# A change to a kernel

A Trainium2 kernel in raw Bass. Each change is traced through the code before it is run; then its result is given, and at the end why.

## The inputs

From the reference program:

~~~python
D_MODEL = 1024
BATCH = 1
SEQ = 256
DEPTH = 2
GRID_W = 64
CTX_LEN = 256
HEAD_DIM = 64
NORM_EPS = 1e-6
POOL_WIDTH = D_MODEL // 4
POOL_WINDOWS = (2, 4, 8, 16)
POOL_GROUP = POOL_WIDTH // 4
GLA_WIDTH = D_MODEL // 4
GLA_DK = 64
GLA_DV = 64
GLA_HEADS = GLA_WIDTH // GLA_DV
GLA_GATE_RANK = 16
GLA_GATE_NORM = 16.0
GLA_CHUNK = 64
ATTN_WIDTH = D_MODEL // 2
ATTN_Q_HEADS = ATTN_WIDTH // HEAD_DIM
ATTN_KV_HEADS = ATTN_Q_HEADS // 4
ATTN_KV_WIDTH = ATTN_KV_HEADS * HEAD_DIM
Q_BLOCK = 128
ROPE_THETA = 10000.0
MLP_HIDDEN = 4 * D_MODEL
IN_SIZES = (POOL_WIDTH,
            GLA_HEADS * GLA_DK, GLA_HEADS * GLA_DK,
            GLA_WIDTH, GLA_WIDTH,
            GLA_GATE_RANK, GLA_GATE_RANK,
            ATTN_WIDTH, ATTN_KV_WIDTH, ATTN_KV_WIDTH)
IN_WIDTH = sum(IN_SIZES)
MIX_WIDTH = POOL_WIDTH + GLA_WIDTH + ATTN_WIDTH
N_MIXERS = 2
RMS_EPS = 1e-6
L2_EPS = 1e-6
GDN_HEADS = 8
GDN_DK = 128
GDN_DV = 128
GDN_CONV = 4
GDN_CHUNK = 64
N_DIL_GROUPS = 3
def setup_inputs(seed=0):
    out = dict(first_inputs(seed))
    for name, value in second_inputs(seed + 1).items():
        if name != "x":
            out[name + "_2"] = value
    return out
def setup_inputs(seed=0):
    import zlib
    import numpy as np
    out = dict(_drawn_inputs(seed))
    spreads = {}
    factors = {'g_mix': 2.881,
     'b_gate': 7.24,
     'g_gla': 7.588,
     'g_q': 8.0,
     'g_k': 8.0,
     'norm_mix_2': 4.828,
     'norm_ffn_2': 5.134,
     'gdn_norm_w_2': 8.0,
     'dil_q_norm_2': 23.267,
     'dil_k_norm_2': 21.939}
    for name, (base, spread) in spreads.items():
        noise = np.random.default_rng([zlib.crc32(name.encode()), seed]).standard_normal(out[name].shape)
        drawn = base * np.exp(spread * noise) if base else spread * noise
        out[name] = __import__('jax').numpy.asarray(drawn.astype(out[name].dtype))
    for name, factor in factors.items():
        out[name] = (out[name] * factor).astype(out[name].dtype)
    return out
~~~

## The kernel

This version passes the check below. Parts that the changes do not touch are left out, as marked.

~~~python
from collections import deque
from contextlib import ExitStack
import numpy as np
import concourse.bass as bass
from concourse import mybir
F32 = mybir.dt.float32
F32R = mybir.dt.float32r
U8 = mybir.dt.uint8
ALU = mybir.AluOpType
ACT = mybir.ActivationFunctionType
AX = mybir.AxisListType
D = 1024
UW = 2080
HID = 4096
FFH = 2816
EPS = 1e-6
NRAW = 3
NW = 2
LEVELS = (1, 2, 4, 8, 16, 32, 64)
NEG = 1.0e30
class Queue:
    def __init__(self, sem):
        self.sem = sem
        self.count = 0
        self.prog = []
        self.seen = {}
    def wait(self, *tokens):
        for t in tokens:
            if t is None:
                continue
            s, v = t
            if self.seen.get(s, 0) < v:
                self.seen[s] = v
                self.prog.append((0, s, v))
    def op(self, fn, *tokens, inc=True):
        self.wait(*tokens)
        if inc:
            self.count += 1
        self.prog.append((1, fn, inc))
        return (self.sem, self.count) if inc else None
    def dma(self, sem, uses, fn, *tokens):
        self.wait(*tokens)
        self.prog.append((2, fn, sem))
        return (sem, 16 * uses)
    def emit(self, eng, sems):
        for kind, a, b in self.prog:
            if kind == 0:
                eng.wait_ge(sems[a], b)
            elif kind == 1:
                ins = a(eng)
                if b:
                    ins.then_inc(sems[self.sem], 1)
            else:
                a(eng).then_inc(sems[b], 16)
class Bank:
    def __init__(self, ap):
        self.ap = ap
        self.w = ()
class Pool:
    def __init__(self, aps):
        self.free = deque(Bank(a) for a in aps)
    def get(self):
        return self.free.popleft()
    def put(self, b, *tokens):
        b.w = tokens
        self.free.append(b)
def merge(*gens):
    live = [[0.0, 1.0 / n, g] for g, n in gens]
    while live:
        x = min(live, key=lambda y: y[0])
        x[0] += x[1]
        if next(x[2], live) is live:
            live = [y for y in live if y is not x]
def chain(*gens):
    for g in gens:
        yield from g
def program(nc, A, out):
    ctx = ExitStack()
    with ctx:
        def sb(name, n, dt=F32):
            return ctx.enter_context(nc.sbuf_tensor(name, [128, n], dt))
        def here():
            return -(-nc.sbuf_base // 32) * 32
        def alias(name, n, dt, offset):
            return nc.alloc_sbuf_tensor_at(name, [128, n], dt, offset=offset)
        sems = {}
        def sem(name):
            sems[name] = ctx.enter_context(nc.semaphore(name))
            return name
        PE, AC, DV, GP, SP = [Queue(sem(n)) for n in ("pe", "act", "dve", "gps", "sp")]
        ar0 = here()
        AR = sb("AR", 15360)
# ... lines 93 to 95 left out
        TH = sb("TH", 4096, F32R)
        TL = sb("TL", 4096, F32R)
        X2 = alias("X2", 2048, F32, th0 + 4 * 2048), alias("X3", 2048, F32, th0 + 4 * 6144)
        CF = sb("CF", 2304)
        MU = sb("MU", 1024, U8)
        PMD = sb("PMD", 2048)
        RAW = sb("RAW", NRAW * 2048)
        whi0 = here()
        WHI = sb("WHI", NW * 2048, F32R)
        wlo0 = here()
        WLO = sb("WLO", NW * 2048, F32R)
        XR = sb("XR", 4096)
        XN = sb("XN", 2048)
        JK = sb("JK", 256)
        R8 = sb("R8", 1536)
        SM = sb("SM", 1744)
        banks = Pool([ctx.enter_context(nc.psum_tensor(f"ps{i}", [128, 512], F32))[:, :] for i in range(8)])
        XRt = XR[:, :].rearrange("p (t d) -> p t d", t=4)
        XNb = Pool([XN[:, 0:1024], XN[:, 1024:2048]])
        def cf(i, n=128):
            return CF[:, 128 * i:128 * i + n]
        IDN, TRIF, TRIB, SSUF, SPRE, ONE16, MSKT, MSKN = [cf(i) for i in range(8)]
        LM = CF[:, 1024:1920].rearrange("p (l n) -> p l n", l=7)
        ROPE = CF[:, 1920:2048].rearrange("p (t c r i) -> p t c r i", t=2, c=2, r=2)
        at = [0]
        def small(n):
            a = at[0]
            at[0] += n
            assert at[0] <= 1744
            return SM[:, a:a + n]
        NH = small(32)
        VC = small(68)
        BMC = small(96)
        CWC = small(96)
        SC2 = small(16).rearrange("p (k s) -> p k s", k=8)
        MODC = small(192).rearrange("p (l s j k) -> p l s j k", l=2, s=2, j=6)
        GS = small(64).rearrange("p (l s j k) -> p l s j k", l=2, s=2, j=2)
        GQK = small(256).rearrange("p (l a d) -> p l a d", l=2, a=2)
        GGLA = small(128).rearrange("p (l d) -> p l d", l=2)
        GNW = small(128)
        DQK = small(128).rearrange("p (a d) -> p a d", a=2)
        ALD = small(16)
        WP = small(256).rearrange("p (l a d) -> p l a d", l=2, a=2)
        stat = Pool([small(32) for _ in range(8)])
        ecol = small(8)
        RT = R8[:, 0:512]
        WG = R8[:, 512:1536].rearrange("p (l n) -> p l n", l=2)
        ROWS = R8[64:66, 0:1024]
        def mm(o, l, r, st, sp, *w, inc=False):
            return PE.op(lambda e: e.matmul(o, l, r, start=st, stop=sp), *w, inc=inc)
        def mm3(o, lh, ll, rh, rl, st, sp, *w, inc=False):
            mm(o, lh, rh, st, False, *w)
            mm(o, lh, rl, False, False)
            return mm(o, ll, rh, False, sp, inc=inc)
        def tr(o, i, *w, inc=False):
            p = i.shape[0]
            q = i.base_partition() if callable(i.base_partition) else i.base_partition
            return PE.op(lambda e: e.transpose(o, i, IDN[q:q + p, q:q + p]), *w, inc=inc)
        def act(o, i, f, *w, **k):
            return AC.op(lambda e: e.activation(o, i, f, **k), *w)
        def cp(q, o, i, *w):
            if q is AC:
                return AC.op(lambda e: e.activation(o, i, ACT.Copy), *w)
            return q.op(lambda e: e.tensor_copy(o, i), *w)
        flip = [0]
        def evac(o, i, *w):
            flip[0] ^= 1
            return cp(AC if flip[0] else DV, o, i, *w)
        def tt(q, o, a, b, op, *w):
            return q.op(lambda e: e.tensor_tensor(o, a, b, op), *w)
        def ts(q, o, a, s1, s2, op0, op1, *w):
            if s2 is None:
                return q.op(lambda e: e.tensor_scalar(o, a, s1, None, op0), *w)
            return q.op(lambda e: e.tensor_scalar(o, a, s1, s2, op0, op1), *w)
        def stt(o, a, s, b, op0, op1, *w):
            return DV.op(lambda e: e.scalar_tensor_tensor(o, a, s, b, op0, op1), *w)
        def red(o, i, op, *w, **k):
            return DV.op(lambda e: e.tensor_reduce(o, i, AX.X, op, **k), *w)
        def recip(o, i, *w):
            return DV.op(lambda e: e.reciprocal(o, i), *w)
        def last(ap, n):
            return ap.unsqueeze(len(ap.shape)).broadcast_to(list(ap.shape) + [n])
        def mid(ap, n):
            return ap.unsqueeze(1).broadcast_to([ap.shape[0], n] + list(ap.shape[1:]))
        def halves(hi, lo, src, *w):
            t = act(hi, src, ACT.Copy, *w)
            return tt(DV, lo, src, hi.bitcast(F32), ALU.subtract, t)
        once = [0]
        def load(o, i, q=SP, *w):
            once[0] += 1
            return q.dma(sem(f"ld{once[0]}"), 1, lambda e: e.dma_start(o, i), *w)
# ... lines 187 to 190 left out
        specs = []
        def plan(name, idx, k0, nk, c0, n, split=True):
            specs.append((name, idx, k0, nk, c0, n, split))
        def plan_tok(name, idx, k, c0, n):
            for k0 in range(0, k, 4):
                plan(name, idx, k0, min(4, k - k0), c0, n)
        def plan_mod(l, c0, c1):
            for ch in range(c0, c1):
                for k0 in (0, 4):
                    plan("w_mod", l, k0, 4, 512 * ch, 512, False)
        IN = [(1312, 512), (1824, 256), (0, 512), (512, 512), (1024, 288)]
        plan_mod(0, 0, 4)
        for l in range(2):
            for c0, n in IN:
                plan_tok("w_in", l, 8, c0, n)
            if l == 0:
                plan_mod(0, 4, 12)
                plan_mod(1, 0, 12)
            for c in range(2):
                plan_tok("w_out", l, 8, 512 * c, 512)
            per = 8 if l == 0 else 16
            for hc in range(32 // per):
                for c in range(per // 2):
                    plan("w_up", l, 0, 8, 128 * per * hc + 256 * c, 256)
                for c in range(2):
                    for k0 in range(0, per, 4):
                        plan("w_down", l, per * hc + k0, 4, 512 * c, 512)
        def plan_ffn(l):
            for c in range(11):
                plan("ffn_w_in_2", l, 0, 8, 256 * c, 256)
                plan("ffn_w_in_2", l, 0, 8, FFH + 256 * c, 256)
            for c in range(2):
                plan_tok("ffn_w_out_2", l, 22, 512 * c, 512)
        plan("gdn_w_in_2", 0, 0, 8, 4096, 16)
        for c in (4, 5, 6, 7, 0, 1, 2, 3, 8, 9, 10, 11):
# ... lines 226 to 245 left out
        def fetch():
            while nxt[0] < len(specs) and raws.free:
                sp = specs[nxt[0]]
                nxt[0] += 1
                name, idx, k0, nk, c0, n, _ = sp
                s = raws.get()
                s.uses += 1
                o = s.ap[:, 0:nk * n].rearrange("p (k n) -> p k n", k=nk)
                i = A[name][idx][128 * k0:128 * (k0 + nk), c0:c0 + n].rearrange("(k p) n -> p k n", p=128)
                tok = SP.dma(s.sem, s.uses, lambda e, o=o, i=i: e.dma_start(o, i), *s.w)
                loaded.append((sp, s, tok))
        def split():
# ... lines 258 to 272 left out
            ready.append((sp, p, v[0], v[1], (th, toks[-1])))
        def take(name, idx, k0, c0):
            fetch()
            while not ready:
                split()
            if loaded and len(ready) < 2 and (not loaded[0][0][6] or pairs.free):
                split()
            sp, holder, hi, lo, toks = ready.popleft()
            assert (sp[0], sp[1], sp[2], sp[4]) == (name, idx, k0, c0), (sp, name, idx, k0, c0)
            return holder, hi, lo, toks
        def done_with(holder, t):
            if isinstance(holder.ap, tuple):
                pairs.put(holder, t)
            else:
                raws.put(holder, t)
                fetch()
# ... lines 289 to 292 left out
        def rows(dst, src):
            small_loads.append(load(dst, src, AC))
        v_ap = CF[0:96, 2048:2304].rearrange("p (a n) -> p a n", a=2)
        vr = v_ap[:, 0, :]
        CWR = JK[0:96, 0:128]
# ... lines 298 to 331 left out
        SPC = VC[:, 64:68].rearrange("p (l k) -> p l k", l=2)
# ... lines 333 to 335 left out
        def vector_columns():
            b = banks.get()
            tr(b.ap[:, 0:68], vr[0:68, :], t_cf, *small_loads, *b.w)
            tr(b.ap[:, 128:224], v_ap[0:96, 1, :])
            t = tr(b.ap[:, 256:352], CWR, inc=True)
            cp(DV, VC, b.ap[:, 0:68], t)
            cp(DV, BMC, b.ap[:, 128:224])
            cols.append(cp(DV, CWC, b.ap[:, 256:352]))
            banks.put(b, cols[0])
        def rstd(ssap, n, inv, *w):
            t = ts(GP, ssap, ssap, inv, EPS, ALU.mult, ALU.add, *w)
            return tt(GP, ssap, ssap, NH[:, 0:n], ALU.pow, t, t_nh)
        def rms_rows(src, *w):
            xb, s = XNb.get(), stat.get()
            t = act(xb.ap, src, ACT.Square, *xb.w, *s.w, *w, accum_out=s.ap[:, 0:1])
            return xb, s, rstd(s.ap[:, 0:1], 1, 1.0 / D, t)
        class Turner:
            def __init__(self, nt, g, sh):
                self.g, self.sh = g, sh
                self.hi, self.lo = [x[:, 0:8 * nt].rearrange("p (k t) -> p k t", k=8) for x in (TH, TL)]
                self.wait, self.tok = deque(), {}
            def push(self, src, ti, w, wT):
                if len(self.wait) == 2:
                    self.turn()
                xb, s, t = rms_rows(src, *w)
                t = ts(DV, xb.ap, src, s.ap[:, 0:1], None, ALU.mult, None, t)
                stat.put(s, t)
                self.wait.append((xb, ti, t, wT))
            def turn(self):
                xb, ti, t, wT = self.wait.popleft()
                g, sh = self.g(ti), self.sh(ti)
                toks = []
                for hf in range(2):
# ... lines 369 to 384 left out
                    v = xb.ap[:, 512 * hf:512 * hf + 512].rearrange("p (k t) -> p k t", k=4)
                    ks = slice(4 * hf, 4 * hf + 4)
                    cs = slice(128 * ti, 128 * ti + 128)
                    toks.append(halves(self.hi[:, ks, cs], self.lo[:, ks, cs], v, te, *wT))
                XNb.put(xb, *toks)
                self.tok[ti] = toks
            def flush(self):
                while self.wait:
                    self.turn()
            def all(self):
                return [x for y in self.tok.values() for x in y]
        later = deque()
        def run_later(keep=0):
            while len(later) > keep:
                later.popleft()()
        def gemm_rows(name, idx, k0, nk, c0, n, tiles, lhs, use, w):
            bs = {ti: banks.get() for ti in tiles}
            for ka in range(k0, k0 + nk, 4):
                m = min(4, k0 + nk - ka)
                h, wh, wl, tok = take(name, idx, ka, c0)
                for ti in tiles:
                    for k in range(m):
                        kk = ka - k0 + k
                        lh, ll = lhs(kk, ti)
                        t = mm3(bs[ti].ap[:, 0:n], lh, ll, wh[:, k, :], wl[:, k, :], kk == 0, kk == nk - 1, *tok, *w(kk, ti),
                                *bs[ti].w, inc=(k == m - 1))
                    if ka + 4 >= k0 + nk:
                        if ti == tiles[-1]:
                            done_with(h, t)
                        run_later(1)
                        banks.put(bs[ti], *use(ti, bs[ti].ap[:, 0:n], t))
                    elif ti == tiles[-1]:
                        done_with(h, t)
            return t
        def rows_of(tn):
            return lambda k, ti: (tn.hi[:, k, 128 * ti:128 * ti + 128], tn.lo[:, k, 128 * ti:128 * ti + 128])
        def gemm_cols(name, idx, c0, tn, t0, nt, w):
            h, wh, wl, tok = take(name, idx, 0, c0)
            res = []
            b = None
            for f in range(2):
                if nt == 512 or f == 0:
                    b = banks.get()
                o = b.ap[:, 0:512] if nt == 512 else b.ap[:, 256 * f:256 * f + 256]
                for k in range(8):
                    t = mm3(o, wh[:, k, 128 * f:128 * f + 128], wl[:, k, 128 * f:128 * f + 128],
# ... lines 431 to 435 left out
        UV = AR[:, 0:1024].rearrange("p (t n) -> p t n", t=4)
        UG = AR[:, 1024:2048].rearrange("p (t n) -> p t n", t=4)
        UA = AR[:, 2048:2560].rearrange("p (t n) -> p t n", t=4)
        UK = AR[:, 2560:3072].rearrange("p (t n) -> p t n", t=2)
        QT = AR[:, 3072:5120].rearrange("p (a t) -> p a t", a=4)
        KT = AR[:, 5120:5632]
        GQT = AR[:, 5632:6656].rearrange("p (a t) -> p a t", a=2)
        GKT = AR[:, 6656:7680].rearrange("p (a t) -> p a t", a=2)
        PUf = AR[:, 7680:8704]
        PU = PUf.rearrange("p (t n) -> p t n", t=4)
        BF = AR[:, 9728:10240]
        CB = AR[:, 10240:10752]
        AT = AR[:, 10752:11776]
        DD = AR[:, 11776:13824]
        GA = AR[:, 9728:11776].rearrange("p (s d) -> p s d", s=2)
        W2 = [alias("W2", 4096, F32, whi0), alias("W3", 4096, F32, wlo0)]
        BUFS = [(BF, CB, AT, AR[:, 9728:10752], DD),
# ... lines 453 to 458 left out
        rows_free = [(), ()]
        def modulation(l, c0, c1):
            toks = []
            def turned(ch, m, t):
                j, hf = ch // 2, ch % 2
                b = banks.get()
                for i in range(4):
                    tp = tr(b.ap[:, 2 * i:2 * i + 2], m[:, 128 * i:128 * i + 128], t, *b.w, t_id, inc=(i == 3))
                rows_free[hf] = (tp,)
                te = cp(DV, MODC[:, l, :, j, 4 * hf:4 * hf + 4], b.ap[:, 0:8].rearrange("p (k s) -> p s k", s=2), tp)
                banks.put(b, te)
                toks.append(te)
            before = None
            for ch in range(c0, c1):
                hf = ch % 2
                b = banks.get()
                for k0 in (0, 4):
                    h, v, _, tok = take("w_mod", l, k0, 512 * ch)
                    for k in range(4):
                        t = mm(b.ap[64:66, :], SC2[:, k0 + k, :], v[:, k, :], k0 + k == 0, k0 + k == 7, *tok, t_sc, *b.w,
                               inc=(k == 3))
                    done_with(h, t)
                m = ROWS[:, 512 * hf:512 * hf + 512]
                t = cp(AC, m, b.ap[64:66, :], t, *rows_free[hf])
                banks.put(b, t)
                if before:
                    turned(*before)
                before = (ch, m, t)
                yield
            turned(*before)
            yield
            if not cols:
                vector_columns()
            js = slice(c0 // 2, c1 // 2)
            for sq in range(2):
                t = tt(DV, MODC[:, l, sq, js], MODC[:, l, sq, js], BMv[:, l, js], ALU.add, *toks, cols[0])
            for j in range(2):
                if c0 <= 6 * j + 2 < c1:
                    for sq in range(2):
                        t = stt(GS[:, l, sq, j, :], MODC[:, l, sq, 3 * j + 1, :], 1.0, VCv[:, j, l, :], ALU.add, ALU.mult, t)
                    mod_done[l][j] = t
# ... lines 500 to 510 left out
                    toks.setdefault(sq, []).append(te)
            return toks
        xr_tok = {0: [t_ctx], 1: [t_ctx], 2: [t_x], 3: [t_x]}
        T_free = [[], [], [], []]
        ar_free = [t2, t_mu]
        s_free = ()
        def drive(g):
            for _ in g:
                pass
        drive(modulation(0, 0, 4))
        tn = Turner(512, lambda ti: GS[:, 0, ti // 2, 0, :], lambda ti: MODC[:, 0, ti // 2, 0, :])
        for ti in range(4):
            tn.push(XRt[:, ti, :], ti, [*xr_tok[ti], mod_done[0][0]], T_free[ti])
        tn.flush()
        for l in range(2):
            tiles = [0, 1, 2, 3]
            upd = [0, 1, 2, 3] if l == 0 else [2, 3]
            ST = Pool([AR[:, 13824 + 512 * i:14336 + 512 * i] for i in range(3)])
            PT = Pool([AR[:, 8704 + 512 * i:9216 + 512 * i] for i in range(2)])
            for p_ in (ST, PT):
                for x_ in p_.free:
                    x_.w = tuple(ar_free)
            lhs = rows_of(tn)
            wt = lambda k, ti: tn.tok[ti]
            q_tok, k_tok, av_tok = {}, {}, {}
            def normed(ps, nh, t, g, dst, src, ti, scale, outs, permute):
# ... lines 537 to 565 left out
                def turned():
                    b = banks.get()
                    m = nh // 2
                    for a in range(m):
                        tp = tr(b.ap[:, 128 * a:128 * a + 128], st.ap[:, 128 * a:128 * a + 128], t_, *b.w, inc=(a == m - 1))
                    ST.put(st, tp)
                    te = act(dst, b.ap[:, 0:128 * m].rearrange("p (a t) -> p a t", a=m), ACT.Copy, tp, *ar_free, scale=scale)
                    banks.put(b, te)
                    outs.append(te)
                later.append(turned)
                return (t_ps,)
            def use_aq(ti, ps, t):
                return normed(ps, 8, t, GQK[:, l, 0, :], QT[:, :, 128 * ti:128 * ti + 128], None, ti, 0.125,
                              q_tok.setdefault(ti, []), True)
            def use_akv(ti, ps, t):
                kd = KT[:, 128 * ti:128 * ti + 128].rearrange("p (a t) -> p a t", a=1)
                r = normed(ps[:, 0:128], 2, t, GQK[:, l, 1, :], kd, None, ti, 1.0, k_tok.setdefault(ti, []), False)
                av_tok[ti] = cp(DV, UA[:, ti, :], ps[:, 128:256], t, *ar_free)
                return (*r, av_tok[ti])
            p_tok, gq_tok, gk_tok, gv_tok, gg_tok, r_tok, uk_tok = {}, {}, {}, {}, {}, {}, {}
            def turn2(st, t, dst, scale, outs):
                def turned():
                    b = banks.get()
                    for a in range(2):
                        tp = tr(b.ap[:, 128 * a:128 * a + 128], st.ap[:, 128 * a:128 * a + 128], t, *b.w, inc=(a == 1))
                    ST.put(st, tp)
                    te = act(dst, b.ap[:, 0:256].rearrange("p (a t) -> p a t", a=2), ACT.Copy, tp, *ar_free, scale=scale)
                    banks.put(b, te)
                    outs.append(te)
                later.append(turned)
            def use_pq(ti, ps, t):
                p_tok[ti] = cp(AC, PU[:, ti, :], ps[:, 0:256], t, *ar_free)
                st = ST.get()
                t_ = cp(AC, st.ap[:, 0:256], ps[:, 256:512], *st.w)
                turn2(st, t_, GQT[:, :, 128 * ti:128 * ti + 128], 0.125, gq_tok.setdefault(ti, []))
                return (t_,)
            def use_kv(ti, ps, t):
                gv_tok[ti] = cp(DV, UV[:, ti, :], ps[:, 256:512], t, *ar_free)
                if ti < 2:
                    uk_tok[ti] = cp(DV, UK[:, ti, :], ps[:, 0:256])
                    gv_tok[ti] = uk_tok[ti]
                if ti in upd:
                    st = ST.get()
                    t_ = cp(DV, st.ap[:, 0:256], ps[:, 0:256], *st.w)
                    turn2(st, t_, GKT[:, :, 128 * ti:128 * ti + 128], 1.0, gk_tok.setdefault(ti, []))
                    return (t_,)
                return (gv_tok[ti],)
            def use_gr(ti, ps, t):
                st = ST.get()
                t_ = cp(AC, st.ap[:, 0:32], ps[:, 256:288], t, *st.w)
                if ti in upd:
                    t_ = act(UG[:, ti, :], ps[:, 0:256], ACT.Silu, *ar_free)
                    g4 = UG[:, ti, :].rearrange("p (h d) -> p h d", h=4)
                    gg_tok[ti] = tt(GP, g4, g4, mid(GGLA[:, l, :], 4), ALU.mult, t_, *small_loads)
                def turned():
                    b = banks.get()
                    tp = tr(b.ap[0:32, 0:128], st.ap[:, 0:32], t_, *b.w, inc=True)
                    ST.put(st, tp)
                    r_tok[ti] = cp(DV, RT[0:32, 128 * ti:128 * ti + 128], b.ap[0:32, 0:128], tp, *s_free)
                    banks.put(b, r_tok[ti])
                later.append(turned)
                return (t_,)
            gemm_rows("w_in", l, 0, 8, 1312, 512, upd, lhs, use_aq, wt)
            gemm_rows("w_in", l, 0, 8, 1824, 256, tiles, lhs, use_akv, wt)
            gemm_rows("w_in", l, 0, 8, 0, 512, upd, lhs, use_pq, wt)
            gemm_rows("w_in", l, 0, 8, 512, 512, tiles, lhs, use_kv, wt)
            t_in = gemm_rows("w_in", l, 0, 8, 1024, 288, tiles, lhs, use_gr, wt)
            run_later()
            PB = ST
            mix_tok, s_tok, pu_free = {0: [], 1: []}, [], []
            MH, ML = [x[:, :].rearrange("p (k t) -> p k t", k=8) for x in (TH, TL)]
            def pool_mixer():
                for sq in ((0, 1) if l == 0 else (1,)):
                    b = banks.get()
                    for g in range(4):
                        o = b.ap[64 * (g % 2):64 * (g % 2) + 64, 256 * (g // 2):256 * (g // 2) + 256]
                        for tin in range(2):
                            t = mm(o, PU[:, 2 * sq + tin, 64 * g:64 * g + 64], PMv[:, tin, g, :], tin == 0, tin == 1, t_pm,
                                   p_tok[2 * sq], p_tok[2 * sq + 1], *b.w, inc=(g == 3 and tin == 1))
                    pu_free.append(t)
                    mp = XNb.get()
                    te = evac(mp.ap[:, 0:512], b.ap, t, *mp.w)
                    banks.put(b, te)
                    yield
                    for hf in range(2):
                        b = banks.get()
                        p0 = 64 * hf
                        for a in range(2):
                            t = mm(b.ap[p0:p0 + 64, 256 * a:256 * a + 256], WP[p0:p0 + 64, l, a, :],
                                   mp.ap[p0:p0 + 64, 256 * a:256 * a + 256], True, True, te, *b.w, inc=(a == 1))
                        for a in range(2):
                            v = mp.ap[p0:p0 + 64, 512 + 256 * a:768 + 256 * a]
                            tm = ts(DV, v, b.ap[p0:p0 + 64, 256 * a:256 * a + 256], SPC[p0:p0 + 64, l, a:a + 1], None, ALU.mult,
                                    None, t, *mp.w)
                        banks.put(b, tm)
                        v = mp.ap[p0:p0 + 64, 512:1024].rearrange("p (a t) -> p a t", a=2)
                        cs = slice(256 * sq, 256 * sq + 256)
                        tm = halves(MH[p0:p0 + 64, 0:2, cs], ML[p0:p0 + 64, 0:2, cs], v, tm, t_in)
                        mix_tok[sq].append(tm)
                    XNb.put(mp, *mix_tok[sq])
                    yield
            def attention():
                units = [(sq, qt, h) for sq in ((0, 1) if l == 0 else (1,)) for qt in range(2) for h in range(8)]
                st = [dict() for _ in units]
                ob, sums = {}, {}
                AO = Pool([PUf[:, 0:512], PUf[:, 512:1024]])
                rows_ = deque()
                for step in range(len(units) + 5):
                    if step < len(units):
                        sq, qt, h = units[step]
                        u = st[step]
                        nk = 2 + 2 * sq
                        p0 = 64 * (h // 4)
                        ti = 2 * sq + qt
# ... lines 680 to 682 left out
                        b = banks.get()
                        w_ = [x for tj in range(nk) for x in k_tok[tj]] + q_tok[ti]
                        t = mm(b.ap[:, 0:128 * nk], QT[p0:p0 + 64, h % 4, 128 * ti:128 * ti + 128],
                               KT[p0:p0 + 64, 0:128 * nk], True, True, *w_, *b.w, inc=True)
                        t2 = red(s.ap[:, h:h + 1], b.ap[:, 0:128 * nk], ALU.max, t, *s.w, negate=True)
                        p = u["p"] = PB.get()
                        u["e"] = act(p.ap[:, 0:128 * nk], b.ap[:, 0:128 * nk], ACT.Exp, t2, *p.w, bias=s.ap[:, h:h + 1],
                                     accum_out=s.ap[:, 8 + h:9 + h])
# ... lines 691 to 706 left out
                    if 0 <= step - 3 < len(units):
                        u = st[step - 3]
                        sq, qt, h = units[step - 3]
                        nk = 2 + 2 * sq
                        ti = 2 * sq + qt
                        if h == 0:
# ... lines 713 to 715 left out
                        pt = u["pt"]
                        for i in range(nk):
                            t = mm(b.ap[:, 64 * h:64 * h + 64], pt.ap[:, 128 * i:128 * i + 128], UA[:, i, v0:v0 + 64],
                                   i == 0, i == nk - 1, u["t"], av_tok[i], *b.w, inc=(i == nk - 1))
                        PT.put(pt, t)
                        if h == 7:
                            s = sums[ti]
                            t_ = recip(s.ap[:, 16:24], s.ap[:, 8:16], u["e"])
                            ao = AO.get()
                            t_ = tt(DV, ao.ap.rearrange("p (h d) -> p h d", h=8), b.ap.rearrange("p (h d) -> p h d", h=8),
                                    last(s.ap[:, 16:24], 64), ALU.mult, t, t_, *ao.w, *pu_free)
                            stat.put(s, t_)
                            banks.put(b, t_)
                            rows_.append((step + 2, ti, ao, t_))
                        yield
                    if rows_ and rows_[0][0] <= step:
                        _, ti, ao, t_ = rows_.popleft()
                        b = banks.get()
                        for i in range(4):
                            tp = tr(b.ap[:, 128 * i:128 * i + 128], ao.ap[:, 128 * i:128 * i + 128], t_, *b.w, inc=(i == 3))
                        AO.put(ao, tp)
                        cs = slice(128 * ti, 128 * ti + 128)
                        tm = halves(MH[:, 4:8, cs], ML[:, 4:8, cs], b.ap.rearrange("p (k t) -> p k t", k=4), tp, t_in)
                        banks.put(b, tm)
                        mix_tok[ti // 2].append(tm)
                        yield
            def gla(sq, bufs, free):
                nonlocal s_free
                BF, CB, AT, ATC, DD = bufs
                g_free = (*ar_free, *free)
                ecol = ecols[sq]
                tl = (2 * sq, 2 * sq + 1)
                c0 = 256 * sq
                full = l == 0 or sq == 1
                LA = DD[:, 0:1024].rearrange("p (t n) -> p t n", t=2)
                EX = DD[:, 1024:2048].rearrange("p (t n) -> p t n", t=2)
# ... lines 752 to 784 left out
                if sq == 0:
                    KTL = AT.rearrange("p (t n) -> p t n", t=2)
# ... lines 787 to 873 left out
                QB = DD[:, 0:1024].rearrange("p (d a t) -> p d a t", d=2, a=2)
                KC = DD[:, 1024:1536].rearrange("p (a t) -> p a t", a=2)
                QI = DD[:, 1536:2048].rearrange("p (d a t) -> p d a t", d=2, a=2)
# ... lines 877 to 909 left out
                for i, ti in enumerate(tl):
# ... lines 911 to 943 left out
                    for a in range(2):
                        tp = tr(b.ap[:, 128 * a:128 * a + 128], xb.ap[:, 128 * a:128 * a + 128], t_, *b.w, inc=(a == 1))
                    XNb.put(xb, tp)
                    cs = slice(128 * ti, 128 * ti + 128)
                    tm = halves(MH[:, 2:4, cs], ML[:, 2:4, cs], b.ap[:, 0:256].rearrange("p (a t) -> p a t", a=2), tp, t_in)
                    banks.put(b, tm)
                    mix_tok[sq].append(tm)
                    yield
                s_free = (*s_free, t)
            def modulations():
                yield from modulation(0, 4, 12)
                yield from modulation(1, 0, 12)
            if l == 0:
                p_ = [pairs.get(), pairs.get()]
                w_ = [*p_[0].w, *p_[1].w]
                merge((pool_mixer(), 40), (gla(0, BUFS[0], ()), 25), (gla(1, BUFS[1], w_), 24), (attention(), 100),
                      (modulations(), 23))
                for x_ in p_:
                    pairs.put(x_, *mix_tok[1])
            else:
                def first():
                    w_ = [x for y in XNb.free for x in y.w]
                    yield from gla(0, (None, None, XN[:, 1024:2048], None, XN[:, :]), w_)
                    for x_ in XNb.free:
                        x_.w = s_free
                    yield from pool_mixer()
                merge((first(), 25), (gla(1, BUFS[0], s_free), 25), (attention(), 52))
            seqs = (0, 1) if l == 0 else (1,)
            TMP = Pool([AR[:, 11776 + 512 * i:12288 + 512 * i] for i in range(7)])
            wm = [x for sq in seqs for x in mix_tok[sq]]
            for x_ in TMP.free:
                x_.w = tuple(wm)
            ga_tok = gates(l, 0, seqs, *wm)
            add_tok = {}
            tnr = [None]
            def residual(c0, ga, push=None):
                def use(ti, ps, t):
                    tb = TMP.get()
                    sq = ti // 2
                    t1 = tt(DV, tb.ap, ps, GA[:, sq, c0:c0 + 512], ALU.mult, t, *tb.w, *ga[sq])
                    xs = XRt[:, ti, c0:c0 + 512]
                    t2 = tt(GP, xs, xs, tb.ap, ALU.add, t1, *([add_tok[ti, c0]] if (ti, c0) in add_tok else xr_tok[ti]))
                    TMP.put(tb, t2)
                    add_tok[ti, c0] = t2
                    if push:
                        push(ti, t)
                    return (t1,)
# ... lines 991 to 1002 left out
            HH, HL = [x[:, 0:per * nt].rearrange("p (f t) -> p f t", t=nt) for x in (HHt, HLt)]
# ... lines 1004 to 1038 left out
        GF = AR[:, 14336:15360]
# ... lines 1040 to 1042 left out
        X = lambda i: XRt[:, 2 + i, :]
        def gain(v, l):
            return Turner(256, lambda ti: VCv[:, v, l, :], lambda ti: None)
        tn = gain(2, 0)
        t_f = {}
        for ti in TLs:
# ... lines 1049 to 1053 left out
        for ti in TLs:
            tn.push(X(ti), ti, [t_f[ti]], [T_last])
        tn.flush()
        def add_x(c0, done, push=None):
            def use(ti, ps, t):
                xs = XRt[:, 2 + ti, c0:c0 + 512]
                t1 = tt(DV, xs, xs, ps, ALU.add, t)
                done.setdefault(ti, []).append(t1)
                if push:
                    push(ti, t)
                return (t1,)
            return use
        PMX = PMD
        free = (*ar_free, *t_f.values())
        QKV = AR[:, 0:6144].rearrange("p (c t) -> p c t", c=24)
        ZS = AR[:, 6144:8192].rearrange("p (t n) -> p t n", t=2)
        blk = lambda a: [AR[:, a + 512 * i:a + 512 * i + 512] for i in range(4)]
        NB, TB, TTb = blk(8192), blk(10240), blk(12288)
        AB = AR[:, 14336:14368].rearrange("p (t n) -> p t n", t=2)
        GC = AR[:, 14368:14448].rearrange("p (c j h) -> p c j h", c=2, j=5)
        RAWS = Pool([AR[:, 14448 + 260 * i:14708 + 260 * i] for i in range(3)])
        QKD = [XR[:, 512 * i:512 * i + 512] for i in range(4)]
# ... lines 1076 to 1098 left out
        def silu_of(c0, n):
            v = QKV[:, c0:c0 + n, :]
            t = act(v, v, ACT.Silu, *[c_tok[c0 + i] for i in range(n)])
            for i in range(n):
                c_tok[c0 + i] = t
        h, wh, wl, tok = take("gdn_w_in_2", 0, 0, 4096)
        for ti in TLs:
# ... lines 1106 to 1133 left out
        BE = AB[:, :, 8:16]
# ... lines 1135 to 1166 left out
        def sums_row(gi):
            ch, hg = groups[gi]
            b = banks.get()
            for i in range(4):
                t = mm(b.ap[:, sls[i]], AB[:, ch, 4 * hg + i:4 * hg + i + 1].broadcast_to([128, 128]), TRIF, True, True,
                       st_["g"], *b.w, inc=(i == 3))
            return b, t
# ... lines 1174 to 1233 left out
        def use_z(c0):
            def use(ti, ps, t):
                te = act(ZS[:, ti, c0:c0 + 512], ps, ACT.Silu, t, *free)
                z4 = h4(ZS[:, ti, c0:c0 + 512])
                z_tok[ti].append(tt(GP, z4, z4, mid(GNW, 4), ALU.mult, te))
                return (te,)
            return use
# ... lines 1241 to 1258 left out
        t_in = t_lastin[0]
# ... lines 1260 to 1263 left out
        for x_ in exs.free:
            x_.w = XNb.free[0].w + XNb.free[1].w
        e_w = XNb.free[0].w + XNb.free[1].w
        for gi, (ch, hg) in enumerate(groups):
# ... lines 1268 to 1303 left out
        OH, OL = tn.hi, tn.lo
        def value(gi):
            ch, hg = groups[gi]
            b = banks.get()
            for sl in sls:
                t = mm(b.ap[:, sl], TTb[gi][:, sl], VBb[gi][:, sl], True, ch == 0, t_TT[gi], g_vb[gi], *b.w, inc=True)
                if ch == 1:
                    t = mm(b.ap[:, sl], NB[gi][:, sl], S1[hg][:, sl], False, True, t_wt[hg], t_s1[hg], inc=True)
            t_vn[gi] = evac(VN[gi], b.ap, t, t_TT[gi], t_T[gi])
            banks.put(b, t_vn[gi])
# ... lines 1314 to 1329 left out
            def turned():
                b = banks.get()
                for sl in sls:
                    tp = tr(b.ap[:, sl], o[:, sl], t_, *b.w, inc=True)
                ks, cs = slice(4 * hg, 4 * hg + 4), slice(128 * ch, 128 * ch + 128)
                te = halves(OH[:, ks, cs], OL[:, ks, cs], h4(b.ap), tp, t_in)
                banks.put(b, te)
                o_tok[ch].append(te)
# ... lines 1338 to 1362 left out
        for x_ in XNb.free:
# ... lines 1364 to 1373 left out
        def ffn(l, tn, h_free, nxt_tn):
            HH, HL = [x[:, 0:5632].rearrange("p (f t) -> p f t", t=256) for x in (HHt, HLt)]
            TMP = Pool([AR[:, 11264 + 512 * i:11776 + 512 * i] for i in range(8)])
# ... lines 1377 to 1404 left out
        _, ar_free = ffn(0, fn, [t_wo, *x2_tok], tn)
        QTd, KTd = [AR[:, 3072 * i:3072 * i + 3072].rearrange("p (c t) -> p c t", c=12) for i in range(2)]
        VD = AR[:, 6144:9216].rearrange("p (t n) -> p t n", t=2)
        NRM = Pool([AR[:, 9216 + 512 * i:9728 + 512 * i] for i in range(4)])
        PBd = Pool([AR[:, 11264 + 768 * i:12032 + 768 * i] for i in range(3)])
        PTd = Pool([XR[:, 768 * i:768 * i + 768] for i in range(2)])
        LG = Pool([X2[0][:, 768 * i:768 * i + 768] for i in range(2)])
        for p_ in (NRM, PBd):
            for x_ in p_.free:
                x_.w = tuple(ar_free)
        for p_ in (LG, PTd):
            for x_ in p_.free:
                x_.w = (t_wo, *x2_tok)
        DI = PMD[:, 0:1536].rearrange("p (t g n) -> p t g n", t=2, g=3)
        d_tok = {"q": [], "k": [], "v": []}
        def use_qk(kind, g):
            def use(ti, ps, t):
                p3 = ps.rearrange("p (h d) -> p h d", h=8)
                n = NRM.get()
                n3 = n.ap.rearrange("p (h d) -> p h d", h=8)
                s = stat.get()
                t_ = act(n.ap, ps, ACT.Square, t, *n.w)
                t_ = red(s.ap[:, 0:8], n3, ALU.add, t_, *s.w)
                t_ = rstd(s.ap[:, 0:8], 8, 1.0 / 64, t_)
                t_n = tt(DV, n3, p3, last(s.ap[:, 0:8], 64), ALU.mult, t_, t)
                stat.put(s, t_n)
                t_ = tt(GP, n3, n3, mid(DQK[:, 0 if kind == "q" else 1, :], 8), ALU.mult, t_n)
                def turned():
                    b = banks.get()
                    for i in range(4):
                        tp = tr(b.ap[:, 128 * i:128 * i + 128], n.ap[:, 128 * i:128 * i + 128], t_, *b.w, inc=(i == 3))
                    NRM.put(n, tp)
                    dst = (QTd if kind == "q" else KTd)[:, 4 * g:4 * g + 4, 128 * ti:128 * ti + 128]
                    te = act(dst, h4(b.ap), ACT.Copy, tp, *ar_free, scale=0.125 if kind == "q" else 1.0)
                    banks.put(b, te)
                    d_tok[kind].append(te)
                later.append(turned)
                return (t_n,)
            return use
        def use_v(g):
            def use(ti, ps, t):
                te = evac(VD[:, ti, 512 * g:512 * g + 512], ps, t, *ar_free)
                d_tok["v"].append(te)
                return (te,)
            return use
        wt = lambda k, ti: tn.tok[ti]
# ... lines 1451 to 1456 left out
        units = [(h, qt) for h in range(8) for qt in range(2)]
# ... lines 1458 to 1461 left out
        for step in range(len(units) + 3):
# ... lines 1463 to 1536 left out
        x_done, _ = ffn(1, fn, [t_wo], None)
        t = []
        for ti in TLs:
# ... lines 1540 to 1544 left out
        def _(eng):
            SP.emit(eng, sems)
        @block.scalar
        def _(eng):
            AC.emit(eng, sems)
        @block.vector
        def _(eng):
            DV.emit(eng, sems)
        @block.gpsimd
        def _(eng):
            GP.emit(eng, sems)
        @block.tensor
        def _(eng):
            PE.emit(eng, sems)
# ... lines 1559 to 1595 left out
_INS = ['x', 'c', 'ctx', 'c_ctx', 'w_mod', 'b_mod', 'g_mix', 'w_in', 'w_pool', 's_pool', 'w_gate', 'b_gate', 'g_gla',
# ... lines 1597 to 1599 left out
def kernel(**inputs):
# ... lines 1601 to 1608 left out
    for name, a in given.items():
        arrays[f"in_{name}_dram"] = a
        args[name] = nc.dram_tensor(f"in_{name}_dram", a.shape, _mybir.dt.from_np(a.dtype), kind="ExternalInput").ap()
    o = nc.dram_tensor("out_0_dram", (1, 256, 1024), F32, kind="ExternalOutput").ap()
# ... lines 1613 to 1616 left out
~~~

## The check

Each version is built for the chip and then run in the instruction-level simulator with its race detector on. The run must end, and the outputs must be finite and agree with the reference within bounds. A version can fail by a data race, a semaphore race, a deadlock, NaN or inf, wrong values, a read of memory that it has not written, or a refusal by the build. The simulator fills memory that was never written with NaN and refuses most reads of bytes that still belong to an earlier tile.

## Change 1, to the kernel above

~~~diff
--- before.py
+++ after.py
@@ -71,9 +71,12 @@
         x[0] += x[1]
         if next(x[2], live) is live:
             live = [y for y in live if y is not x]
-def chain(*gens):
-    for g in gens:
-        yield from g
+def drive(g):
+    while True:
+        try:
+            next(g)
+        except StopIteration as e:
+            return e.value
 def program(nc, A, out):
     ctx = ExitStack()
     with ctx:
@@ -198,14 +201,22 @@
             for ch in range(c0, c1):
                 for k0 in (0, 4):
                     plan("w_mod", l, k0, 4, 512 * ch, 512, False)
-        IN = [(1312, 512), (1824, 256), (0, 512), (512, 512), (1024, 288)]
+        ATT, REST = [(1824, 256), (1312, 512)], [(1024, 288), (0, 512), (512, 512)]
+        MODS = [(0, ch) for ch in range(4, 12)] + [(1, ch) for ch in range(12)]
+        NMIX = 9
         plan_mod(0, 0, 4)
         for l in range(2):
-            for c0, n in IN:
+            for c0, n in ATT:
                 plan_tok("w_in", l, 8, c0, n)
-            if l == 0:
-                plan_mod(0, 4, 12)
-                plan_mod(1, 0, 12)
+            mods = deque(MODS if l == 0 else ())
+            for c0, n in REST:
+                plan_tok("w_in", l, 8, c0, n)
+                for _ in range(NMIX // 3):
+                    if mods:
+                        m = mods.popleft()
+                        plan_mod(m[0], m[1], m[1] + 1)
+            for m in mods:
+                plan_mod(m[0], m[1], m[1] + 1)
             for c in range(2):
                 plan_tok("w_out", l, 8, 512 * c, 512)
             per = 8 if l == 0 else 16
@@ -397,7 +408,9 @@
         def run_later(keep=0):
             while len(later) > keep:
                 later.popleft()()
-        def gemm_rows(name, idx, k0, nk, c0, n, tiles, lhs, use, w):
+        def gemm_rows(*a):
+            return drive(gemm_steps(*a))
+        def gemm_steps(name, idx, k0, nk, c0, n, tiles, lhs, use, w):
             bs = {ti: banks.get() for ti in tiles}
             for ka in range(k0, k0 + nk, 4):
                 m = min(4, k0 + nk - ka)
@@ -415,6 +428,7 @@
                         banks.put(bs[ti], *use(ti, bs[ti].ap[:, 0:n], t))
                     elif ti == tiles[-1]:
                         done_with(h, t)
+                    yield
             return t
         def rows_of(tn):
             return lambda k, ti: (tn.hi[:, k, 128 * ti:128 * ti + 128], tn.lo[:, k, 128 * ti:128 * ti + 128])
@@ -514,9 +528,6 @@
         T_free = [[], [], [], []]
         ar_free = [t2, t_mu]
         s_free = ()
-        def drive(g):
-            for _ in g:
-                pass
         drive(modulation(0, 0, 4))
         tn = Turner(512, lambda ti: GS[:, 0, ti // 2, 0, :], lambda ti: MODC[:, 0, ti // 2, 0, :])
         for ti in range(4):
@@ -625,14 +636,7 @@
                     banks.put(b, r_tok[ti])
                 later.append(turned)
                 return (t_,)
-            gemm_rows("w_in", l, 0, 8, 1312, 512, upd, lhs, use_aq, wt)
-            gemm_rows("w_in", l, 0, 8, 1824, 256, tiles, lhs, use_akv, wt)
-            gemm_rows("w_in", l, 0, 8, 0, 512, upd, lhs, use_pq, wt)
-            gemm_rows("w_in", l, 0, 8, 512, 512, tiles, lhs, use_kv, wt)
-            t_in = gemm_rows("w_in", l, 0, 8, 1024, 288, tiles, lhs, use_gr, wt)
-            run_later()
-            PB = ST
-            mix_tok, s_tok, pu_free = {0: [], 1: []}, [], []
+            mix_tok, s_tok, att_rows = {0: [], 1: []}, [], []
             MH, ML = [x[:, :].rearrange("p (k t) -> p k t", k=8) for x in (TH, TL)]
             def pool_mixer():
                 for sq in ((0, 1) if l == 0 else (1,)):
@@ -642,7 +646,6 @@
                         for tin in range(2):
                             t = mm(o, PU[:, 2 * sq + tin, 64 * g:64 * g + 64], PMv[:, tin, g, :], tin == 0, tin == 1, t_pm,
                                    p_tok[2 * sq], p_tok[2 * sq + 1], *b.w, inc=(g == 3 and tin == 1))
-                    pu_free.append(t)
                     mp = XNb.get()
                     te = evac(mp.ap[:, 0:512], b.ap, t, *mp.w)
                     banks.put(b, te)
@@ -668,9 +671,11 @@
                 units = [(sq, qt, h) for sq in ((0, 1) if l == 0 else (1,)) for qt in range(2) for h in range(8)]
                 st = [dict() for _ in units]
                 ob, sums = {}, {}
-                AO = Pool([PUf[:, 0:512], PUf[:, 512:1024]])
-                rows_ = deque()
-                for step in range(len(units) + 5):
+                PB = Pool([AR[:, 11776 + 512 * i:12288 + 512 * i] for i in range(4)])
+                for x_ in PB.free:
+                    x_.w = tuple(ar_free)
+                w_xn = [x for y in XNb.free for x in y.w]
+                for step in range(len(units) + 3):
                     if step < len(units):
                         sq, qt, h = units[step]
                         u = st[step]
@@ -721,24 +726,25 @@
                         if h == 7:
                             s = sums[ti]
                             t_ = recip(s.ap[:, 16:24], s.ap[:, 8:16], u["e"])
-                            ao = AO.get()
-                            t_ = tt(DV, ao.ap.rearrange("p (h d) -> p h d", h=8), b.ap.rearrange("p (h d) -> p h d", h=8),
-                                    last(s.ap[:, 16:24], 64), ALU.mult, t, t_, *ao.w, *pu_free)
+                            ao = XN[:, 512 * ti:512 * ti + 512]
+                            t_ = tt(DV, ao.rearrange("p (h d) -> p h d", h=8), b.ap.rearrange("p (h d) -> p h d", h=8),
+                                    last(s.ap[:, 16:24], 64), ALU.mult, t, t_, *w_xn)
                             stat.put(s, t_)
                             banks.put(b, t_)
-                            rows_.append((step + 2, ti, ao, t_))
+                            att_rows.append((ti, ao, t_))
                         yield
-                    if rows_ and rows_[0][0] <= step:
-                        _, ti, ao, t_ = rows_.popleft()
-                        b = banks.get()
-                        for i in range(4):
-                            tp = tr(b.ap[:, 128 * i:128 * i + 128], ao.ap[:, 128 * i:128 * i + 128], t_, *b.w, inc=(i == 3))
-                        AO.put(ao, tp)
-                        cs = slice(128 * ti, 128 * ti + 128)
-                        tm = halves(MH[:, 4:8, cs], ML[:, 4:8, cs], b.ap.rearrange("p (k t) -> p k t", k=4), tp, t_in)
-                        banks.put(b, tm)
-                        mix_tok[ti // 2].append(tm)
-                        yield
+            def attended():
+                for ti, ao, t in att_rows:
+                    b = banks.get()
+                    for i in range(4):
+                        tp = tr(b.ap[:, 128 * i:128 * i + 128], ao[:, 128 * i:128 * i + 128], t, *b.w, inc=(i == 3))
+                    cs = slice(128 * ti, 128 * ti + 128)
+                    tm = halves(MH[:, 4:8, cs], ML[:, 4:8, cs], b.ap.rearrange("p (k t) -> p k t", k=4), tp, t_in)
+                    banks.put(b, tm)
+                    mix_tok[ti // 2].append(tm)
+                    yield
+                for x_ in XNb.free:
+                    x_.w = (tp,)
             def gla(sq, bufs, free):
                 nonlocal s_free
                 BF, CB, AT, ATC, DD = bufs
@@ -950,24 +956,47 @@
                     mix_tok[sq].append(tm)
                     yield
                 s_free = (*s_free, t)
-            def modulations():
-                yield from modulation(0, 4, 12)
-                yield from modulation(1, 0, 12)
+            more = iter(())
+            if l == 0:
+                def modulations():
+                    yield from modulation(0, 4, 12)
+                    yield from modulation(1, 0, 12)
+                more = modulations()
+            t_in = None
+            def projections():
+                nonlocal t_in
+                for (c0, n), ts_, use in zip(REST, (tiles, upd, tiles), (use_gr, use_pq, use_kv)):
+                    t_in = yield from gemm_steps("w_in", l, 0, 8, c0, n, ts_, lhs, use, wt)
+                    for _ in range(NMIX // 3):
+                        next(more, None)
+                        yield
+                run_later()
+            gemm_rows("w_in", l, 0, 8, 1824, 256, tiles, lhs, use_akv, wt)
+            gemm_rows("w_in", l, 0, 8, 1312, 512, upd, lhs, use_aq, wt)
+            pj = projections()
+            for _ in range(4):
+                next(pj)
+            run_later()
+            merge((pj, 29 if l == 0 else 25), (attention(), 104 if l == 0 else 52))
+            a_free = tuple(t for _, _, t in att_rows)
             if l == 0:
                 p_ = [pairs.get(), pairs.get()]
                 w_ = [*p_[0].w, *p_[1].w]
-                merge((pool_mixer(), 40), (gla(0, BUFS[0], ()), 25), (gla(1, BUFS[1], w_), 24), (attention(), 100),
-                      (modulations(), 23))
+                def others():
+                    yield from attended()
+                    yield from pool_mixer()
+                merge((others(), 40), (gla(0, BUFS[0], a_free), 25), (gla(1, BUFS[1], w_), 24), (more, 12))
                 for x_ in p_:
                     pairs.put(x_, *mix_tok[1])
             else:
                 def first():
+                    yield from attended()
                     w_ = [x for y in XNb.free for x in y.w]
                     yield from gla(0, (None, None, XN[:, 1024:2048], None, XN[:, :]), w_)
                     for x_ in XNb.free:
                         x_.w = s_free
                     yield from pool_mixer()
-                merge((first(), 25), (gla(1, BUFS[0], s_free), 25), (attention(), 52))
+                merge((first(), 25), (gla(1, BUFS[0], (*s_free, *a_free)), 25))
             seqs = (0, 1) if l == 0 else (1,)
             TMP = Pool([AR[:, 11776 + 512 * i:12288 + 512 * i] for i in range(7)])
             wm = [x for sq in seqs for x in mix_tok[sq]]
~~~

### Trace

1. The hunks in order.
 a. `chain` goes; a module-level `drive` returns the generator's value.
 b. The weight plan becomes ATT, REST and MODS: nine mods interleaved with REST, eleven after.
 c. `gemm_rows` wraps a new generator `gemm_steps`, which yields after each tile.
 d. The local `drive` goes.
 e. The five w_in calls, the `PB = ST` alias and `pu_free` go; `att_rows` arrives.
 f. `attention` gets its own PB, four slots at AR 11776..13824, and writes its rows into `XN[:, 512*ti:...]`.
 g. `attended` transposes those rows later and resets `XNb` tokens.
 h. `more`, `projections`, a first merge with attention and a second merge without it.

2. Does the order of weights taken match the plan? ATT is taken as 1824 then 1312, as called. REST is zipped with (use_gr, use_pq, use_kv) and (tiles, upd, tiles): 1024 to gr, 0 to pq, 512 to kv, the same pairs as before. After each REST entry three `next(more, None)` run. The first eight resume `modulation(0, 4, 12)` and take channels 4 to 11. The ninth leaves the loop, calls `turned(*before)` and takes nothing, while the plan counted (1, 0) there. No w_in entry follows the third REST block, so the next take is still (1, 0). In layer 1 `mods` is empty and `more` is `iter(())`. The assertion in `take` holds.

3. Can a take starve? `gemm_steps` holds a pair across yields, but only attention runs between them and it takes no weights; `done_with(h, t)` runs on the last tile before the next `take`. At the two `pairs.get()` calls the next specs are at least eleven mods, unsplit, so no w_out half has been split ahead and both pairs are free. `split` is partly left out; of its two printed uses in `take` only the second, with `len(ready) < 2`, tests `pairs.free`.

4. Step counts against the weights. REST yields 8 + 8 + 8 in layer 0, plus 9, less the 4 taken early: 29. Layer 1: 8 + 4 + 8 + 9 - 4 = 25. Both equal the constants. Are the q and k tokens complete when attention begins? After four `next(pj)` no use_gr has run; the following `run_later()` drains the last aq closure, so `q_tok` and `k_tok` are filled.

5. PSUM banks: `Pool.get` on an empty pool would fail at build. During the first merge pj holds at most four of eight, attention one output bank across yields, plus one or two inside a step. Modulation runs when the gemm has returned its banks. At most about seven are in use. Lines of `attention` are left out, but its bank use there is not in the diff. The matmuls with `start` open accumulation in separate banks from attention's; the Trainium skill's PSUM page says a first matmul clears bits over its own bank and quadrants only, so interleaving with gemm banks loses no partial sum.

6. ST: three slots at 13824..15360. `run_later(1)` leaves one closure, the new use adds one: two slots held by closures. Attention no longer competes. PB needs 128*nk <= 512 columns, and four slots replace three. PB ends at 13824 exactly, where ST starts, and PT stays at 8704..9728.

7. PB lies on DD. Could gla(0) write DD while PE still reads P? Every `ao` write waits t, the last PV matmul of its row, which follows the transposes of P on PE; the TensorE page says matmuls complete in program order. `a_free` holds all those DVE tokens and goes into `g_free`. gla's left-out lines place the waits; `g_free = (*ar_free, *free)` is the printed mechanism, also relied on for `w_` in BUFS[1]. In layer 1 gla(1) takes BUFS[0] with `(*s_free, *a_free)`, so that side is covered too.

8. What occupied PB's bytes before layer 1? TMP slots from layer 0's residuals. Their readers are GP additions into XR; the Turner reads XR, the projections wait `tn.tok`, and all four tiles pass through the akv gemm before any score. The Exp follows the scores, so the order is transitive besides `ar_free`.

9. XN: four rows of 512 fill 2048 columns. The earlier readers are the Turner's halves; `w_xn` gathers both buffers' tokens on attention's first step, when both are free, and each row write waits them. Does anyone get an XN buffer before `attended` has transposed all rows? In layer 0 `others` runs attended's four yields and the token reset by about 4/40 of the merge. The printed XN use in gla is at its end, in the `for i, ti in enumerate(tl)` loop near step 20 of 25. Pool mixing follows `attended` in the same generator. Then `x_.w = (tp,)` guards later writers: the last transpose on PE comes after the other three.

10. In layer 1 `first` runs attended before gla(0) writes XN; `w_` is read after the reset. This delays gla(0) by two steps against gla(1). Could gla(1) use states or XN too early? gla(0) is not `full` there, while gla(1) reaches its output only at the end of 25 steps. The exact steps are left out; the lag is small, but this margin cannot be counted.

11. TH and TL: halves for attention now run after the first merge, and wait `t_in`, set by `t_in = yield from` through `nonlocal`. Its last value is the last w_in matmul, so no writer overtakes a projection read. Pool mixing and gla also start after that merge. In attention no TH write remains.

12. Removed waits: `pu_free` guarded rows written over PU; the rows no longer go to PU. AO's slot reuse goes too, since each ti has its own place. `range(len(units) + 3)` still reaches the last unit at step - 3. `recip` still waits `u["e"]`. ROWS at partitions 64:66 does not meet RT's written partitions 0:33.

13. Deadlock: each token is created before its waiter in build order, so the queues admit that order. The operands keep their kinds: fp32 SBUF transposes into PSUM, and no GPSIMD access to PSUM is added.

14. No printed line yields a fault. The riskiest new access is PB over DD, closed by `a_free` in `g_free`; next is XN holding rows while gla runs, closed by attended running first. Residual doubt lies in gla's hidden waits and the two-step lag in layer 1. The forecast is a pass.

Verdict before the run: it passes the check (chance of passing: 77 in 100).

### Result

The version passed the check.

## Why change 1 passed

A near version failed with a data race:

~~~text
RaceCondition: Single-core race (core 0)
WRITE(TH) without proper synchronization with prior op READ(TH) which is PE instruction #843, but this WRITE is only synchronized with PE instructions through #836.
Prior Instruction I-7861 :  PE Matmult out=[dt.float32@ps2_set:[[512, 128], [1, 512]]] in=[dt.float32r@WLO_set+2048:[[4096, 128], [1, 512]], dt.float32r@TH_set+2304:[[4096, 128], [1, 128]]] start_tensor_calc=False stop_tensor_calc=False tile_size=(128, 128) tile_position=(0, 0) 
[cut]
~~~

From that version to this one (the hunks that bear on the fault; one other is left out):

~~~diff
--- before.py
+++ after.py
@@ -637,5 +637,5 @@
                 later.append(turned)
                 return (t_,)
-            mix_tok, s_tok = {0: [], 1: []}, []
+            mix_tok, s_tok, att_rows = {0: [], 1: []}, [], []
             MH, ML = [x[:, :].rearrange("p (k t) -> p k t", k=8) for x in (TH, TL)]
             def pool_mixer():
@@ -729,22 +727,23 @@
                             s = sums[ti]
                             t_ = recip(s.ap[:, 16:24], s.ap[:, 8:16], u["e"])
-                            ao = AO.get()
-                            t_ = tt(DV, ao.ap.rearrange("p (h d) -> p h d", h=8), b.ap.rearrange("p (h d) -> p h d", h=8),
-                                    last(s.ap[:, 16:24], 64), ALU.mult, t, t_, *ao.w)
+                            ao = XN[:, 512 * ti:512 * ti + 512]
+                            t_ = tt(DV, ao.rearrange("p (h d) -> p h d", h=8), b.ap.rearrange("p (h d) -> p h d", h=8),
+                                    last(s.ap[:, 16:24], 64), ALU.mult, t, t_, *w_xn)
                             stat.put(s, t_)
                             banks.put(b, t_)
-                            rows_.append((step + 2, ti, ao, t_))
+                            att_rows.append((ti, ao, t_))
                         yield
-                    if rows_ and rows_[0][0] <= step:
-                        _, ti, ao, t_ = rows_.popleft()
-                        b = banks.get()
-                        for i in range(4):
-                            tp = tr(b.ap[:, 128 * i:128 * i + 128], ao.ap[:, 128 * i:128 * i + 128], t_, *b.w, inc=(i == 3))
-                        AO.put(ao, tp)
-                        cs = slice(128 * ti, 128 * ti + 128)
-                        tm = halves(MH[:, 4:8, cs], ML[:, 4:8, cs], b.ap.rearrange("p (k t) -> p k t", k=4), tp, t_in)
-                        banks.put(b, tm)
-                        mix_tok[ti // 2].append(tm)
-                        yield
+            def attended():
+                for ti, ao, t in att_rows:
+                    b = banks.get()
+                    for i in range(4):
+                        tp = tr(b.ap[:, 128 * i:128 * i + 128], ao[:, 128 * i:128 * i + 128], t, *b.w, inc=(i == 3))
+                    cs = slice(128 * ti, 128 * ti + 128)
+                    tm = halves(MH[:, 4:8, cs], ML[:, 4:8, cs], b.ap.rearrange("p (k t) -> p k t", k=4), tp, t_in)
+                    banks.put(b, tm)
+                    mix_tok[ti // 2].append(tm)
+                    yield
+                for x_ in XNb.free:
+                    x_.w = (tp,)
             def gla(sq, bufs, free):
                 nonlocal s_free
@@ -980,13 +979,17 @@
             run_later()
             merge((pj, 29 if l == 0 else 25), (attention(), 104 if l == 0 else 52))
-            a_free = (*mix_tok[0], *mix_tok[1])
+            a_free = tuple(t for _, _, t in att_rows)
             if l == 0:
                 p_ = [pairs.get(), pairs.get()]
                 w_ = [*p_[0].w, *p_[1].w]
-                merge((pool_mixer(), 40), (gla(0, BUFS[0], a_free), 25), (gla(1, BUFS[1], w_), 24), (more, 12))
+                def others():
+                    yield from attended()
+                    yield from pool_mixer()
+                merge((others(), 40), (gla(0, BUFS[0], a_free), 25), (gla(1, BUFS[1], w_), 24), (more, 12))
                 for x_ in p_:
                     pairs.put(x_, *mix_tok[1])
             else:
                 def first():
+                    yield from attended()
                     w_ = [x for y in XNb.free for x in y.w]
                     yield from gla(0, (None, None, XN[:, 1024:2048], None, XN[:, :]), w_)
~~~

The easiest place to break is TH. It holds the projections' input, and its columns are reused for the mixer rows through `MH` and `ML`. The transpose and `halves(MH[:, 4:8, cs], ...)` now stand in `attended`. That runs after `merge((pj, ...), (attention(), ...))` has ended, so every projection matmul has been built and `t_in` is the last one's token.

In the near version the same lines stood inside `attention`, merged with `pj`. A write there waits `tp` and the `t_in` of that moment. Those cover only PE work already built, while `gemm_steps` goes on to build matmuls that still read TH as `lhs`. The message fits: the write is ordered through PE #836, the reader is #843. The reader's `TH_set+2304`, taken in elements, is 4*512 + 256, which is k = 4 of tile 2. That is likely a 512-wide REST projection meeting the attention write to `MH[:, 4:8, cs]` (the writer is not named). Had the write landed first, the projection would have read mixer rows (not run).

The rule comes from the code: a wait covers only instructions built before its token. The TensorE page's in-order matmul completion carries that token over all earlier ones.

On a chip. No chip run of this version is shown, and a pass in the simulator leaves that open.

The trace in hindsight. The forecast was right. Step 11 decided it: the TH writes come after the first merge and wait the final `t_in`. No step's conclusion is found false. Step 4 speaks of one last aq closure, but `run_later(1)` and the use after it leave two pending, as step 6 counts; `run_later()` drains both. Recounted: 8 + 8 + 8 + 9 - 4 = 29, 8 + 4 + 8 + 9 - 4 = 25, PB ends at 11776 + 2048 = 13824, and XN's four rows fill 2048.

Step 14 ranks PB over DD as riskiest; the near run shows that TH, closed in step 11, was the place that broke. Steps 5, 7, 9 and 10 rested partly on left-out lines of `attention` and gla, and "near step 20 of 25" is an estimate. The finished build settles the doubt about bank supply; the pass settles those about gla's waits and the two-step lag for this simulator run only.

To carry over. When a projection is interleaved with a consumer that writes into the projection's own input buffer, check that every matmul reading the columns it overwrites is built before the write, since a token taken midway covers only earlier work.
